# Hybrid block: attention, gated linear attention, conv-gated FFN with RMS norms

A Trainium2 kernel in Tile, and a series of changes to it. Each change is traced through the code, then its result is given.

The kernel cuts the large weight matrices into chunks. For each chunk `split_steps` writes a high half and a low half (tags `wh` and `wl`, but one `slot` tile for a chunk in `o1`), and the matmuls of a chunk run three per product into one of eight PSUM banks. The main loop splits up to two chunks ahead, while generators for attention and gated linear attention advance on `tick`. The feed-forward input product uses seven chunks per group, made from weight and activation blocks and their sums, and the output product collects in eight banks with its last `TAIL` chunks deferred. Tiles come from tagged pools with fixed slot counts (`slot` 14, `t2` 7, `t4` 3, `raw` 4, `wh` 4, `wl` 3). Matmuls and transposes keep program order on the PE through `order`, and tracked reads and writes, with the edges added by `lookup`, `pool` and `in_order`, order the rest.

## The inputs

The reference program's inputs, by name, type and shape:

~~~text
x: float32 [1, 512, 1024]
ln_mix_g: float32 [1, 1024]
w_in: float32 [1, 1024, 5904]
q_norm_g: float32 [1, 64]
k_norm_g: float32 [1, 64]
sinks: float32 [1, 8]
w_gk_up: float32 [1, 16, 512]
b_gk: float32 [1, 512]
gla_norm_g: float32 [1, 256]
w_branch_a: float32 [1, 512, 1024]
w_branch_b: float32 [1, 1024, 1024]
w_out: float32 [1, 1024, 1024]
ln_ffn_g: float32 [1, 1024]
w_ffn_in: float32 [1, 1024, 5632]
conv_w: float32 [1, 3, 2816]
conv_b: float32 [1, 2816]
w_ffn_out: float32 [1, 2816, 1024]
~~~

## The kernel

This version passes the check below. Parts that the changes do not touch are left out, as marked.

~~~python
from contextlib import ExitStack, contextmanager
import concourse.bass as bass
import concourse.tile as tile
from concourse import mybir
from concourse.masks import make_identity
from concourse._compat import with_exitstack
F32 = mybir.dt.float32
F32R = mybir.dt.float32r
U32 = mybir.dt.uint32
AF = mybir.ActivationFunctionType
ALU = mybir.AluOpType
AX = mybir.AxisListType.X
P = 128
S = 512
D = 1024
NB = S // P
KT = D // P
HQ, HKV, DH = 8, 2, 64
HB, DK, DV = 4, 128, 256
RANK = 16
FF = 2816
NF = FF // P
EPS = 1e-6
O_QA, O_KA, O_QB, O_KB, O_VB, O_RB, O_GK, O_GA, O_GB = 0, 512, 768, 1280, 1792, 2816, 3840, 3856, 4880
STAGES = (32, 8, 2, 1)
NEG = -1.0e30
ALL = slice(None)
@with_exitstack
def hybrid_trunk(ctx: ExitStack, tc: tile.TileContext, x, ln_mix_g, w_in, q_norm_g, k_norm_g, sinks, w_gk_up,
# ... lines 30 to 34 left out
    const = ctx.enter_context(tc.tile_pool(name="const", bufs=1))
    wpool = ctx.enter_context(tc.tile_pool(name="wpool", bufs=1))
    apool = ctx.enter_context(tc.tile_pool(name="apool", bufs=1))
    tpool = ctx.enter_context(tc.tile_pool(name="tpool", bufs=1))
    dram = ctx.enter_context(tc.tile_pool(name="dram", bufs=1, space=bass.MemoryType.DRAM))
    spill = dram.tile([S, D], F32, tag="spill", name="spill")
    psum = ctx.enter_context(tc.tile_pool(name="psum", bufs=1, space=bass.MemoryType.PSUM))
    uid = [0]
    def nm(s):
        uid[0] += 1
        return f"{s}_{uid[0]}"
    def ctile(shape, name, dt=F32):
        return const.tile(shape, dt, tag=name, name=name)
    def slot(name, dt=F32):
        return apool.tile([P, 2048], dt, tag="slot", name=nm(name), bufs=14)
    def tmp(shape, name, dt=F32):
        n = 1
        for d in shape[1:]:
            n *= d
        tag, size, bufs = ("t0", 16, 12) if n <= 16 else ("t2", 514, 7) if n <= 514 else ("t4", 1040, 3)
        t = tpool.tile([P, size], dt, tag=tag, name=nm(name), bufs=bufs)[0:shape[0], 0:n]
        if len(shape) == 4:
            return t.rearrange("p (a b c) -> p a b c", a=shape[1], b=shape[2])
        return v3(t, shape[1]) if len(shape) == 3 else t
    def bank(name="ps"):
        return psum.tile([P, 512], F32, tag="ps", name=nm(name), bufs=8)
    def v3(ap, a):
        return ap.rearrange("p (a b) -> p a b", a=a)
    def order(ins):
        return tc.keep_in_program_order(ins)
    def matmul(ps, lhsT, rhs, start, stop, more=False):
        order(nc.tensor.matmul(ps, lhsT, rhs, start=start, stop=stop, skip_group_check=more))
    tabled = []
    def lookup(out, src, func, **kw):
        ins = nc.scalar.activation(out, src, func, **kw).ins
        if tabled:
            tc.add_manual_dep(ins, tabled[-1], mybir.DependencyInfo(
                mybir.DependencyClass.NoSync, mybir.DependencyReason.DATA), reason="lookup")
        tabled.append(ins.name)
    pooled = []
    def pool(ins):
        ins = ins.ins
        if pooled:
            tc.add_manual_dep(ins, pooled[-1], mybir.DependencyInfo(
                mybir.DependencyClass.NoSync, mybir.DependencyReason.DATA), reason="pool")
        pooled.append(ins.name)
    def transpose(ps, src, idn):
        order(nc.tensor.transpose(ps, src, idn))
    @contextmanager
    def in_order():
        traced = nc.cur_bb.bb.instructions
        first = len(traced)
        yield
        prev = {}
        for ins in traced[first:]:
            if ins.engine in prev:
                tc.add_manual_dep(ins, prev[ins.engine], mybir.DependencyInfo(
                    mybir.DependencyClass.NoSync, mybir.DependencyReason.DATA), reason="in_order")
            prev[ins.engine] = ins.name
    clock, streams, done = [0.0], [], set()
    def step(s):
        try:
            s[0] = clock[0] + next(s[1])
        except StopIteration:
            streams.remove(s)
    def tick(us):
        clock[0] += us
        for s in list(streams):
            if s[0] <= clock[0]:
                step(s)
    def spawn(gen):
        streams.append([clock[0], gen])
        return streams[-1]
    def drain(s):
        while s in streams:
            step(s)
    xs = [slot("x01"), slot("x23")]
    xt = [v3(xs[b // 2], 2)[:, b % 2, :] for b in range(NB)]
    nc.sync.dma_start(xt[0], x[0:P, :])
    mix_rows = tmp([KT, P], "mix_rows")
    nc.scalar.dma_start(mix_rows, ln_mix_g[0].rearrange("(k p) -> k p", p=P))
    ident = ctile([P, P], "ident")
# ... lines 117 to 120 left out
    w3 = tmp([P, S], "w3")
    nc.gpsimd.memset(w3, 0.0)
    for i in range(3):
        nc.scalar.dma_start(w3[32 * i:32 * i + RANK, :], w_gk_up[0])
    warm = bank("warm")
    def fill(n):
        for _ in range(n):
            matmul(warm[:, 0:P], ident, ident, True, True)
    fill(7)
    mix_g = ctile([P, KT], "mix_g")
    r_col, r_row = ctile([P, NB], "r_col"), ctile([P, S], "r_row")
    R_CW, R_CB, R_BG, R_GN, R_Q, R_K, NR = 0, 66, 88, 92, 94, 95, 96
# ... lines 133 to 135 left out
    def load_params():
        rows = tmp([P, P], "prm_rows")
        nc.sync.dma_start(rows[R_CW:R_CB, :], conv_w[0].rearrange("w (j p) -> (w j) p", p=P))
        nc.sync.dma_start(rows[R_CB:R_BG, :], conv_b[0].rearrange("(j p) -> j p", p=P))
        nc.sync.dma_start(rows[R_BG:R_GN, :], b_gk[0].rearrange("(j p) -> j p", p=P))
        nc.sync.dma_start(rows[R_GN:R_Q, :], gla_norm_g[0].rearrange("(j p) -> j p", p=P))
        for i in range(2):
            nc.sync.dma_start(rows[R_Q:R_K, i * DH:(i + 1) * DH], q_norm_g)
            nc.sync.dma_start(rows[R_K:NR, i * DH:(i + 1) * DH], k_norm_g)
        nc.sync.dma_start(sink, sinks.broadcast_to([P, HQ]))
        return rows
    def params(rows):
        ps = bank()
        transpose(ps[:, 0:NR], rows[0:NR, :], ident[0:NR, 0:NR])
        nc.vector.tensor_copy(prm, ps[:, 0:NR])
        nc.vector.tensor_scalar_mul(prm[:, R_Q:R_K], prm[:, R_Q:R_K], DH ** -0.5)
    def make_masks():
        low = ctile([P, P], "low")
        nc.gpsimd.memset(low, 1.0)
        nc.gpsimd.affine_select(out=low, in_=low, compare_op=ALU.is_ge, fill=0.0, base=0, pattern=[[-1, P]],
                                channel_multiplier=1)
        upp = ctile([P, P], "upp")
        nc.gpsimd.memset(upp, 1.0)
        nc.gpsimd.affine_select(out=upp, in_=upp, compare_op=ALU.is_ge, fill=0.0, base=0, pattern=[[1, P]],
                                channel_multiplier=-1)
        slow = ctile([P, P], "slow")
        nc.gpsimd.memset(slow, 1.0)
        nc.gpsimd.affine_select(out=slow, in_=slow, compare_op=ALU.is_ge, fill=0.0, base=-1, pattern=[[-1, P]],
                                channel_multiplier=1)
        for L in STAGES:
            per = 4 if L > 1 else 2
            ng = P // (per * L)
            m = ctile([P, per - 1, ng], f"smask{L}")
            nc.gpsimd.memset(m, 1.0)
            for j in range(per - 1):
                nc.gpsimd.affine_select(out=m[:, j, :], in_=m[:, j, :], compare_op=ALU.is_ge, fill=0.0, base=-j * L,
                                        pattern=[[-per * L, ng]], channel_multiplier=1)
                nc.gpsimd.affine_select(out=m[:, j, :], in_=m[:, j, :], compare_op=ALU.is_ge, fill=0.0,
                                        base=(j + 1) * L - 1, pattern=[[per * L, ng]], channel_multiplier=-1)
            mask[L] = m
        mask.update(low=low, upp=upp, slow=slow)
    units, chunks = [], []
    def unit(loads, shape):
        units.append((loads, shape, []))
        return len(units) - 1
    def chunk(u, sl, shape, mm):
        chunks.append((u, sl, shape, mm))
    loaded = {}
    def load(u):
        if u in loaded or u >= len(units):
            return
        loads, shape, _ = units[u]
        n = shape[0] * shape[1]
        t = wpool.tile([P, 2048], F32, tag="raw", name=nm("raw"), bufs=4)[:, :n]
        t = v3(t, shape[0])
        for dst, src in loads:
            nc.sync.dma_start(t[:, dst[0], dst[1]], src)
        loaded[u] = t
    split, o1 = {}, []
    def do_split(i):
        if i not in split and i < len(chunks):
            run(split_steps(i))
    def split_steps(i):
        u, sl, shape, _ = chunks[i]
        if callable(sl):
            assert sl(False)
        for uu in range(u, u + 3 if i > 1 else 2):
            load(uu)
        n = shape[0] * shape[1]
        src = sl(True) if callable(sl) else loaded[u][:, sl[0], sl[1]]
        if i in o1:
            t = slot("wo1", F32R)
            h, l = t[:, 0:n], t[:, D:D + n]
        else:
            h, l = (wpool.tile([P, 1088], F32R, tag=t, name=nm(t), bufs=n_)[:, :n] for t, n_ in (("wh", 4), ("wl", 3)))
        split[i] = h, l = [t.rearrange("p (a b) -> p a b", a=shape[0]) for t in (h, l)]
        half = shape[0] // 2 if i < 2 else shape[0]
        for k in range(0, shape[0], half):
            k = slice(k, k + half)
            if i == 0:
                nc.vector.tensor_copy(h[:, k], src[:, k])
            else:
                nc.scalar.copy(h[:, k], src[:, k])
            nc.vector.tensor_sub(l[:, k], src[:, k], h[:, k].bitcast(F32))
            yield
    def mm3(ps, lh, ll, rh, rl, first, last, more=False):
        matmul(ps, lh, rh, first, False, more)
        matmul(ps, lh, rl, False, False, more)
        matmul(ps, ll, rh, False, last, more)
    def rstd(ss, n, scale, name, r=None):
        t = tmp([P, n], name + "_v")
        nc.vector.tensor_scalar(t, ss, scale, EPS, ALU.mult, ALU.add)
        r = tmp([P, n], name + "_r") if r is None else r
        nc.gpsimd.tensor_tensor(r, t, neghalf[:, 0:n], ALU.pow)
        return r
    class Halves:
        def __init__(self, pair):
            self.pair = pair
        def __getitem__(self, sl):
            p, k, t = sl
            return self.pair[k // 4][p, k % 4, t]
    def act_pair(tag):
        return [Halves([v3(slot(tag + part, F32R), 4) for _ in range(2)]) for part in "hl"]
    def norm(src, gain, out):
        ss = tmp([P, 1], "nss")
        nc.scalar.activation(out, src, AF.Square, accum_out=ss)
        r = rstd(ss, 1, 1.0 / D, "n")
        nc.vector.scalar_tensor_tensor(out, src, r, gain, ALU.mult, ALU.mult)
    def mix_steps(b):
        tok = slice(b * P, (b + 1) * P)
        pss = [bank() for _ in range(2)]
        tiles = [(k, pss[k // 4][:, k % 4 * P:(k % 4 + 1) * P], mix_g[:, k:k + 1]) for k in range(KT)]
        for k, ps, _ in tiles:
            transpose(ps, xt[b][:, k * P:(k + 1) * P], ident)
# ... lines 250 to 258 left out
    def mix_norm(b):
        ss, sq = tmp([P, 1], "nss"), tmp([P, D], "t4a")
        if b == 2:
            nc.vector.scalar_tensor_tensor(sq, xt[b], 1.0, xt[b], ALU.mult, ALU.mult, accum_out=ss)
        else:
            nc.scalar.activation(sq, xt[b], AF.Square, accum_out=ss)
        rstd(ss, 1, 1.0 / D, "n", r_col[:, b:b + 1])
    AOP = ("a11", "a12", "a22", "s1", "s2", "s3", "s4")
    aop, araw = {}, []
    def aop_tiles(names):
        for n in names:
            t = slot(n, F32R)
            aop[n] = [v3(t[:, 1024 * i:1024 * (i + 1)], 4) for i in range(2)]
    def part(n, src, c):
        h, l = (t[:, :, c] for t in aop[n])
        nc.scalar.copy(h, src)
        nc.vector.tensor_sub(l, src, h.bitcast(F32))
    def transpose_steps(h, b):
        if b % 2 == 0:
            t = slot(f"araw{b // 2}")
            araw.append([v3(t[:, 1024 * i:1024 * (i + 1)], 4) for i in range(2)])
        c = slice(b % 2 * P, (b % 2 + 1) * P)
        pss = [bank() for _ in range(2)]
        for half, ps in enumerate(pss):
            for i in range(4):
                k = 4 * half + i
                transpose(ps[:, i * P:(i + 1) * P], h[:, k * P:(k + 1) * P], ident)
        yield
        for half, ps in enumerate(pss):
            if b < 2:
                part(AOP[half], v3(ps, 4), c)
            nc.scalar.copy(araw[b // 2][half][:, :, c], v3(ps, 4))
    def sums(b):
        c = slice(b % 2 * P, (b % 2 + 1) * P)
        (a11, a12), (a21, a22) = ([t[:, :, c] for t in q] for q in araw)
        s3, s1, s2, s4 = (tmp([P, 4, P], n) for n in ("s3", "s1", "s2", "s4"))
        nc.vector.tensor_sub(s3, a21, a11)
        part("s3", s3, c)
        nc.vector.tensor_sub(s1, a21, a22)
        part("s1", s1, c)
        nc.vector.tensor_sub(s2, a11, s1)
        part("s2", s2, c)
        nc.gpsimd.tensor_sub(s4, a12, s2)
        part("a22", a22, c)
        part("s4", s4, c)
    def run(steps):
        for _ in steps:
            pass
    hT = act_pair("act")
    st = {}
    def tok_major(act, key, ncols, kts, first, last, evac):
        def mm(i):
            H, L = act()
            if first:
                st[key] = [bank() for _ in range(NB)]
            wh, wl = split[i]
            for j, k in enumerate(kts):
                for b in range(NB):
                    sl = (slice(None), k, slice(b * P, (b + 1) * P))
                    f, l_ = first and j == 0, last and j == len(kts) - 1
                    ps = st[key][b][:, 0:ncols]
                    mm3(ps, H[sl], L[sl], wh[:, j, :], wl[:, j, :], f, l_)
                    if l_:
                        evac(b, ps)
                    tick(3 * ncols / 2400)
            if last:
                done.add(key)
        return mm
    def col_major(act, kt, evac, ncol=1, toks=None):
        def mm(i):
            H, L = act()
            wh, wl = split[i]
            for c in range(ncol):
                ps = bank()
                for t0, t1 in toks or ((0, S),):
                    for k in range(kt):
                        w = slice(c * P, (c + 1) * P)
                        mm3(ps[:, t0:t1], wh[:, k, w], wl[:, k, w], H[:, k, t0:t1], L[:, k, t0:t1], k == 0,
                            k == kt - 1)
                        if k == kt - 1 and t1 == S:
                            evac(c, ps)
                        tick(3 * (t1 - t0) / 2400)
        return mm
    def win(c0, c1, k0=0, k1=KT, w=w_in):
        return w.rearrange("(k p) c -> p k c", p=P)[:, k0:k1, c0:c1]
    act_h = lambda: hT
# ... lines 345 to 349 left out
    def kvg(b, half, parts=(0, 1, 2)):
        if (half, parts[0]) == (0, 0):
            st["kvg", b] = bank()[:, 0:272]
        for part in parts:
            act, w = hT[part == 2], split[half][part == 1]
            for k in range(4):
                matmul(st["kvg", b], act[:, 4 * half + k, b * P:(b + 1) * P], w[:, k, :], half + part + k == 0,
                       half + part + k == 6)
    def kvg_out(b):
        nc.scalar.mul(zk[:, b, :], st["kvg", b], r_col[:, b:b + 1])
    def tok_group(act, key, w, c0, evac):
        for u2 in range(2):
            u = unit([((ALL, ALL), win(c0, c0 + 512, 4 * u2, 4 * u2 + 4, w))], (4, 512))
            for c in range(2):
                k0 = 4 * u2 + 2 * c
                chunk(u, (slice(2 * c, 2 * c + 2), slice(0, 512)), (2, 512),
                      tok_major(act, key, 512, (k0, k0 + 1), k0 == 0, k0 == 6, evac))
    def col_group(act, w, c0, ntile, evac):
        for j in range(0, ntile, 2):
            u = unit([((ALL, ALL), win(c0 + j * P, c0 + (j + 2) * P, 0, KT, w))], (KT, 256))
            for c in range(2):
                chunk(u, (slice(0, KT), slice(c * P, (c + 1) * P)), (KT, P),
                      col_major(act, KT, lambda _, ps, j=j + c: evac(j, ps)))
    zqs = []
    def zq(b):
        if not zqs:
            zqs.append(v3(slot("zq"), NB))
        return zqs[0][:, b, :]
    tok_group(act_h, "qa", w_in, O_QA, lambda b, ps: nc.scalar.mul(zq(b), ps, r_col[:, b:b + 1]))
    qk = []
    def qk_evac(which):
        def f(j, ps):
            if not qk:
                qk.extend(v3(slot("qk"), 2 * HB) for _ in range(2))
            for pair in range(2):
                o, t = qk[pair][:, HB * which + j, :], slice(256 * pair, 256 * pair + 256)
                if which == 0:
                    nc.vector.scalar_tensor_tensor(o, ps[:, t], DK ** -0.5, r_row[:, t], ALU.mult, ALU.mult)
                else:
                    nc.vector.tensor_tensor(o, ps[:, t], r_row[:, t], ALU.mult)
        return f
# ... lines 391 to 393 left out
    def vb(b):
        if not vb_s:
            vb_s.extend((slot("vb01"), slot("vb23")))
        return v3(vb_s[b // 2], 2)[:, b % 2, :]
    for half in range(2):
        tok_group(act_h, f"vb{half}", w_in, O_VB + 512 * half,
                  lambda b, ps, half=half: nc.scalar.mul(vb(b)[:, half * 512:(half + 1) * 512], ps, r_col[:, b:b + 1]))
    gates = {}
    def gate(which, j):
        key = (which, j // 4)
        if key not in gates:
            gates[key] = v3(slot(f"gate{which}"), 4)
        return gates[key][:, j % 4, :]
    def gate_evac(which):
        def f(j, ps):
            g = gate(which, j)
            nc.vector.tensor_tensor(g, ps, r_row, ALU.mult)
            if which == "a":
                lookup(g, g, AF.Sigmoid)
        return f
    col_group(act_h, w_in, O_GA, KT, gate_evac("a"))
    yaT, ybT, mT = [], [], []
    n_a = len(chunks)
    for j in range(0, KT, 4):
        u = unit([((ALL, ALL), win(j * P, (j + 4) * P, 0, 4, w_a))], (4, 512))
        for c in range(2):
            def evac_a(c2, ps, j=j + 2 * c):
                g = gate("a", j + c2)
                nc.vector.tensor_tensor(g, ps, g, ALU.mult)
            chunk(u, (slice(0, 4), slice(c * 256, (c + 1) * 256)), (4, 256), col_major(lambda: yaT, 4, evac_a, 2))
    col_group(act_h, w_in, O_GB, KT, gate_evac("b"))
    n_rb0 = len(chunks)
    def rb_evac(half):
        def f(b, ps):
            y = vb(b)[:, half * 512:(half + 1) * 512]
            s = tmp([P, 512], "t2a")
            r = r_col[:, b:b + 1]
            lookup(s, ps, AF.Sigmoid, scale=r)
            nc.vector.scalar_tensor_tensor(s, ps, r, s, ALU.mult, ALU.mult)
            nc.vector.tensor_tensor(y, y, s, ALU.mult)
        return f
    for half in range(2):
        tok_group(act_h, f"rb{half}", w_in, O_RB + 512 * half, rb_evac(half))
    n_rb = len(chunks)
    def evac_b(j, ps):
        if not mT:
            for n in ("mh", "ml"):
                mT.append([v3(slot(n, F32R), 4) for _ in range(2)])
        H, L = (m[j // 4][:, j % 4, :] for m in mT)
        g = gate("b", j)
        nc.vector.tensor_tensor(g, ps, g, ALU.mult)
        nc.vector.tensor_tensor(g, g, gate("a", j), ALU.add)
        nc.scalar.copy(H, g)
        nc.vector.tensor_sub(L, g, H.bitcast(F32))
    def branch_first(i):
        if i < n_rb + 2:
            return
        pss = [bank() for _ in range(3)]
        for half in range(2):
            if half:
                drain(busy["yb"])
            H, L = ybT[half]
            for c, ps in enumerate(pss):
                wh, wl = split[n_rb + c]
                for k in range(4):
                    kk = 4 * half + k
                    mm3(ps, wh[:, kk, :], wl[:, kk, :], H[:, k, :], L[:, k, :], kk == 0, kk == KT - 1)
                    tick(3 * S / 2400)
                if half:
                    evac_b(c, ps)
    act_y = lambda: (Halves([ybT[0][0], ybT[1][0]]), Halves([ybT[0][1], ybT[1][1]]))
    for j in range(0, KT, 2):
        u = unit([((ALL, ALL), win(j * P, (j + 2) * P, 0, KT, w_b))], (KT, 256))
        for c in range(2):
            chunk(u, (slice(0, KT), slice(c * P, (c + 1) * P)), (KT, P), branch_first if j + c < 3 else
                  col_major(act_y, KT, lambda _, ps, j=j + c: evac_b(j, ps)))
    x1s = []
    def x1(b):
        return v3(x1s[b // 2], 2)[:, b % 2, :]
    act_m = lambda: (Halves(mT[0]), Halves(mT[1]))
    def out_evac(b, ps):
        y = x1(b)[:, 0:512]
        nc.vector.tensor_tensor(y, ps, y, ALU.add)
    tok_group(act_m, "o0", w_o, 0, out_evac)
    n_o0 = len(chunks)
    for u2 in range(2):
        u = unit([((ALL, ALL), win(512, 1024, 4 * u2, 4 * u2 + 4, w_o))], (4, 512))
        for c in range(2):
            o1.append(len(chunks))
            def mm_o1(i, end=len(o1) == 4):
                if not end:
                    return
                H, L = act_m()
                for b in range(NB):
                    ps = bank()
                    for k in range(KT):
                        wh, wl = (t[:, k % 2, :] for t in split[o1[k // 2]])
                        sl = (slice(None), k, slice(b * P, (b + 1) * P))
                        mm3(ps, H[sl], L[sl], wh, wl, k == 0, k == KT - 1)
                        if b and k == 5:
                            run(transpose_steps(h, b - 1))
                    y = x1(b)[:, 512:1024]
                    nc.vector.tensor_tensor(y, ps, y, ALU.add)
                    h = tmp([P, D], "h2")
                    norm(x1(b), st["g2"], h)
                    nc.sync.dma_start(spill[b * P:(b + 1) * P, :], x1(b))
                    do_split(i + 1 + b)
                st["h2"] = h
            chunk(u, (slice(2 * c, 2 * c + 2), slice(0, 512)), (2, 512), mm_o1)
    n_o = len(chunks)
    gT_s = []
    def gT(j):
        while len(gT_s) <= j // 4:
            gT_s.append(v3(slot("gT"), 4))
        return gT_s[j // 4][:, j % 4, :]
    def ffn_group(j):
        rows = w_fi.rearrange("(k p) c -> p k c", p=P)
        ca, cu = (slice(o + j * P, o + (j + 2) * P) for o in (0, FF))
        lo, hi = slice(0, 4), slice(4, 8)
        u1 = unit([((lo, ALL), rows[:, lo, ca]), ((hi, ALL), rows[:, lo, cu])], (KT, 256))
        u2 = unit([((lo, ALL), rows[:, hi, cu]), ((hi, ALL), rows[:, hi, ca])], (KT, 256))
        B = {}
        q = lambda u, h: loaded[u][:, h, :]
        add = lambda *a: pool(nc.gpsimd.tensor_add(*a))
        def sums_for(p):
            if not B:
                load(u1)
                load(u2)
                B.update(b11=q(u1, lo), b12=q(u1, hi), b22=q(u2, lo), b21=q(u2, hi))
            after = {"t2": "b11", "t4": "t1"}.get(p)
            if p in have:
                return True
            if after and at[after] not in split:
                return False
            have.add(p)
            if p == "t3":
                if not t1s:
                    t = slot("t1")
                    t1s.extend(v3(t[:, 1024 * i:1024 * (i + 1)], 4) for i in range(2))
                B["t1"] = t1s[j // 2 % 2]
                add(B["t1"], B["b11"], B["b12"])
                add(B["b12"], B["b12"], B["b22"])
            elif p == "t2":
                add(B["b11"], B["t1"], B["b22"])
            elif p == "t4":
                add(B["t1"], B["b11"], B["b21"])
            return True
        B_OF = {"a11": "b11", "s3": "t3", "s1": "t1", "s2": "t2", "a12": "b21", "a22": "t4", "s4": "b22"}
        place = {"t3": "b12", "t2": "b11", "t4": "t1"}
        at, have = {}, set()
        G = {}
        def mm_of(a):
            def mm(i):
                if a in ("a12", "s4"):
                    ps, new = G["a11" if a == "a12" else "s1"], False
                else:
                    ps, new = bank(), True
                    G[a] = ps
                (H, L), (wh, wl) = aop[a], split[i]
                for c in range(2):
                    o, w = ps[:, 256 * c:256 * (c + 1)], slice(c * P, (c + 1) * P)
                    for k in range(4):
                        mm3(o, wh[:, k, w], wl[:, k, w], H[:, k, :], L[:, k, :], new and c + k == 0,
                            (c, k) == (1, 3), not new)
                evac(a)
            return mm
        def evac(a):
            two = lambda t: v3(t, 2)
            gj = gT2(j)
            if a == "a11":
                G["v"] = tmp([P, S], "v")
                nc.scalar.copy(G["v"], G[a])
                G["a"] = tmp([P, 2, S + 2], "conva")
                pool(nc.gpsimd.memset(G["a"][:, :, 0:2], 0.0))
            elif a == "s2":
                nc.vector.tensor_sub(G["v"], G["s2"], G["v"])
                G["w"] = tmp([P, S], "w")
                nc.vector.tensor_add(G["w"], G["s3"], G["v"])
                nc.vector.tensor_add(gj[:, :, 256:S], two(G["s1"]), two(G["w"]))
            elif a == "a12":
                nc.scalar.copy(G["a"][:, :, 2:258], two(G["a11"]))
            elif a == "a22":
                A = G["a"]
                nc.vector.tensor_sub(A[:, :, 258:S + 2], two(G["a22"]), two(G["w"]))
                G["t"] = []
                for c in range(2):
                    t = tmp([P, S], "t2a")
                    col = lambda w: prm[:, R_CW + w * NF + j + c:R_CW + w * NF + j + c + 1]
                    nc.scalar.activation(t, A[:, c, 2:S + 2], AF.Identity,
                                         bias=prm[:, R_CB + j + c:R_CB + j + c + 1], scale=col(2))
                    nc.vector.scalar_tensor_tensor(t, A[:, c, 1:S + 1], col(1), t, ALU.mult, ALU.add)
                    nc.vector.scalar_tensor_tensor(t, A[:, c, 0:S], col(0), t, ALU.mult, ALU.add)
                    lookup(t, t, AF.Silu)
                    G["t"].append(t)
            elif a == "s4":
                nc.vector.tensor_add(gj[:, :, 0:256], two(G["s1"]), two(G["v"]))
                for c, t in enumerate(G["t"]):
                    pool(nc.gpsimd.tensor_mul(gj[:, c, :], gj[:, c, :], t))
        def add_chunk(a):
            p = B_OF[a]
            at[p] = len(chunks)
            chunk(u2, lambda ready: B[place.get(p, p)] if ready else sums_for(p), (4, 256), mm_of(a))
        return add_chunk
    t1s = []
    def gT2(j):
        gT(j)
        return gT_s[j // 4][:, j % 4:j % 4 + 2, :]
    SEQ = ("a11", "s3", "s1", "s2", "a12", "a22", "s4")
    first = [ffn_group(j) for j in (0, 2)]
    for a in ("a11", "a12"):
        for f in first:
            f(a)
    for f in first:
        for a in SEQ:
            if a not in ("a11", "a12"):
                f(a)
    for j in range(4, NF, 2):
        f = ffn_group(j)
        for a in SEQ:
            f(a)
    n_fi = len(chunks)
    fo_act = []
    def fo_split(j):
        if j < 2:
            H, L = tmp([P, S], "gh", F32R), tmp([P, S], "gl", F32R)
        else:
            if j == 2:
                fo_act.extend(act_pair("act"))
            H, L = (t[:, j % KT, :] for t in fo_act)
        nc.scalar.copy(H, gT(j))
        nc.vector.tensor_sub(L, gT(j), H.bitcast(F32))
        return H, L
    TAIL = 3
    fo = {}
    def fo_mm(i, j, b, half, wh, wl, H, L):
        ps = st["fo"][b][half]
        t, w = slice(b * P, (b + 1) * P), slice(half * 512, (half + 1) * 512)
        matmul(ps, H[:, t], wh[:, 0, w], start=j == 0, stop=False)
        matmul(ps, H[:, t], wl[:, 0, w], start=False, stop=False)
        matmul(ps, L[:, t], wh[:, 0, w], start=False, stop=j == NF - 1)
    early = {}
    def fo_chunk(j):
        def mm(i):
            if j == 0:
                st["fo"] = [[bank() for _ in range(2)] for _ in range(NB)]
            fo[j] = (i, j) + (split[i], early.pop(j, None) or fo_split(j))
            if j < NF - TAIL:
                for b in range(NB):
                    for half in range(2):
                        fo_mm(i, j, b, half, *split[i], *fo[j][3])
            elif j == NF - 1:
                for b in range(NB):
                    for half in range(2):
                        for jj in range(NF - TAIL, NF):
                            ii, _, (wh, wl), (H, L) = fo[jj]
                            fo_mm(ii, jj, b, half, wh, wl, H, L)
                        w = slice(half * 512, (half + 1) * 512)
                        o = tmp([P, 512], "t2a")
                        nc.vector.tensor_tensor(o, st["fo"][b][half], x1(b)[:, w], ALU.add)
                        nc.sync.dma_start(out[b * P:(b + 1) * P, w], o)
        return mm
    for j in range(0, NF, 2):
        u = unit([((ALL, ALL), w_fo.rearrange("(k p) c -> p k c", p=P)[:, j:j + 2, :])], (2, D))
        for c in range(2):
            chunk(u, (slice(c, c + 1), slice(0, D)), (1, D), fo_chunk(j + c))
    gla = {}
    def gla_gates():
        yield 1
        params(gla.pop("rows"))
        rb = tmp([P, NB, P], "rb")
        nc.vector.tensor_copy(rb, r_col.unsqueeze(2).broadcast_to([P, NB, P]))
        ps = bank()
        for b in range(NB):
            transpose(ps[:, b * P:(b + 1) * P], rb[:, b, :], ident)
        nc.vector.tensor_copy(r_row, ps)
        Bc = gla["B"] = v3(slot("bc"), HB)
        g3, keep = tmp([P, NB, P], "g3"), tmp([P, S], "keep")
        nc.gpsimd.memset(g3, 0.0)
        for i in range(3):
            nc.gpsimd.tensor_copy(g3[:, :, 32 * i:32 * i + RANK], zk[:, :, 256:272])
        nc.gpsimd.memset(keep, 1.0)
        nc.gpsimd.memset(v3(keep, NB)[:, :, 0:1], 0.0)
        wst, gst = tmp([P, S], "wst", F32R), tmp([P, S], "gst", F32R)
        nc.scalar.copy(wst, w3)
        nc.vector.tensor_sub(wst[32:64, :], w3[32:64, :], wst[32:64, :].bitcast(F32))
        yield 2
        ps = bank()
        for b in range(NB):
            transpose(ps[:, b * P:(b + 1) * P], g3[:, b, :], ident)
        nc.scalar.copy(gst, ps)
        nc.vector.tensor_sub(gst[64:96, :], ps[64:96, :], gst[64:96, :].bitcast(F32))
        yield 3
        ms = []
        for h in range(HB):
            ps = bank()
            matmul(ps, wst[:, h * DK:(h + 1) * DK], gst, True, True)
            bias = prm[:, R_BG + h:R_BG + h + 1]
            m = tmp([P, S], "t2b")
            nc.scalar.activation(Bc[:, h, :], ps, AF.Abs, bias=bias)
            nc.vector.tensor_scalar(m, ps, bias, 0.0, ALU.add, ALU.min)
            ms.append(m)
            yield 0.7
        lookup(Bc, Bc, AF.Exp, scale=-1.0)
        lookup(Bc, Bc, AF.Ln, bias=1.0)
        yield 2
        for h, m in enumerate(ms):
            nc.vector.tensor_tensor(m, m, Bc[:, h, :], ALU.subtract)
            nc.vector.tensor_tensor_scan(Bc[:, h, :], keep, m, 0.0, ALU.mult, ALU.add)
            yield 2
    def gla_stream():
# ... lines 704 to 706 left out
        def parts(n):
            t2 = slice(n % 2 * P, (n % 2 + 1) * P)
            return gla["B"][:, :, n * P:(n + 1) * P], qk[n // 2][:, 0:HB, t2], qk[n // 2][:, HB:2 * HB, t2]
        def stage(n, L):
# ... lines 711 to 714 left out
            Q = [tmp([P, 2, 192], "stQ") for _ in range(2)]
            if L > 1:
                K = tmp([P, HB, P], "stK")
# ... lines 718 to 721 left out
            else:
                K = kn
# ... lines 724 to 743 left out
        def prefetch(i):
            if i < len(seq):
                ahead[i] = stage(*seq[i])
        prefetch(0)
        yield 8
        for n in range(NB):
            Bn, qn, kn = parts(n)
            Bl = Bn[:, :, P - 1:P]
            A = As[n % 2]
# ... lines 753 to 828 left out
    def yb_transpose(half):
        ybT.append([v3(slot(s, F32R), 4) for s in ("ybh", "ybl")])
        H, L = ybT[half]
# ... lines 832 to 855 left out
    def attn_stream():
# ... lines 857 to 940 left out
        H, L = yaT
        for k in range(4):
            src = zqs[0].rearrange("p b (k t) -> p k b t", k=4)[:, k, :, :]
            nc.scalar.copy(v3(H[:, k, :], NB), src)
            nc.vector.tensor_sub(v3(L[:, k, :], NB), src, v3(H[:, k, :], NB).bitcast(F32))
            yield 1
        done.add("attn")
    def gate_sigmoids():
        for key in (("b", 0), ("b", 1)):
            for j in range(4):
                g = gates[key][:, j, :]
                lookup(g, g, AF.Sigmoid)
                yield 2
    load(0)
    nc.sync.dma_start(xt[1], x[P:2 * P, :])
    load(1)
    for b in range(2, NB):
        nc.sync.dma_start(xt[b], x[b * P:(b + 1) * P, :])
    t = [mix_steps(b) for b in range(NB)]
    w = [split_steps(i) for i in range(2)]
    def go(*steps):
        for g in steps:
            next(g)
    with in_order():
        ps = bank()
        transpose(ps[:, 0:KT], mix_rows[0:KT, 0:P], ident[0:KT, 0:KT])
        nc.vector.tensor_copy(mix_g, ps[:, 0:KT])
        go(t[0], t[0], w[0], w[0], t[0], t[0])
        fill(3)
# ... lines 970 to 992 left out
        kvg(3, 1)
        kvg_out(3)
        make_masks()
    busy = {}
    for i in range(len(chunks)):
        if i < 2:
            continue
        for k in range(3):
            do_split(i + k)
        for k in range(3, 6):
            if i + k < len(chunks) and callable(chunks[i + k][1]):
                chunks[i + k][1](False)
        if i == 2:
            gla["rows"] = load_params()
            busy["gates"] = spawn(gla_gates())
        if i == n_o0 - 4:
            x1s.extend((slot("x1a"), slot("x1b")))
            for b in range(NB):
                nc.sync.dma_start(x1(b), x[b * P:(b + 1) * P, :])
            st["g2"] = tmp([P, D], "g2")
            nc.sync.dma_start(st["g2"], ln_ffn_g.broadcast_to([P, D]))
        if i == n_o0:
            aop_tiles(AOP[:2])
        if i == n_o:
            aop_tiles(AOP[2:])
            sums(2)
        if i == n_o + 2:
            run(transpose_steps(st["h2"], NB - 1))
            sums(3)
        if i == n_fi - 3:
            early[0] = fo_split(0)
        if i == n_fi + 2:
            x1s[:] = [slot("x1c"), slot("x1d")]
            for b in range(NB):
                nc.sync.dma_start(x1(b), spill[b * P:(b + 1) * P, :])
        if i == n_a:
            drain(busy["attn"])
            if "gla" not in busy:
                busy["gla"] = spawn(gla_stream())
        if i == n_rb0 + 3:
            drain(busy["gla"])
            spawn(gate_sigmoids())
        if i == n_rb - 4:
            busy["yb"] = spawn(yb_transpose(0))
        if i == n_rb:
            drain(busy["yb"])
            busy["yb"] = spawn(yb_transpose(1))
        chunks[i][3](i)
        if "qa" in done and "attn" not in busy:
            drain(busy["gates"])
            busy["attn"] = spawn(attn_stream())
        if "vb0" in done and "gla" not in busy and busy["attn"] not in streams:
            drain(busy["gates"])
            busy["gla"] = spawn(gla_stream())
_INS = ["x", "ln_mix_g", "w_in", "q_norm_g", "k_norm_g", "sinks", "w_gk_up", "b_gk", "gla_norm_g", "w_branch_a",
        "w_branch_b", "w_out", "ln_ffn_g", "w_ffn_in", "conv_w", "conv_b", "w_ffn_out"]
_OUTS = [((1, 512, 1024), "float32")]
def kernel(**inputs):
    import numpy as _np
    import concourse.bacc as _bacc
    import concourse.tile as _tile
    from concourse import mybir as _mybir
    from concourse.bass_utils import run_bass_kernel_spmd as _run
    nc = _bacc.Bacc("TRN2", target_bir_lowering=False, num_devices=1)
    arrays, args = {}, []
    for name in _INS:
        a = _np.ascontiguousarray(inputs[name])
        arrays[f"in_{name}_dram"] = a
        args.append(nc.dram_tensor(f"in_{name}_dram", a.shape, _mybir.dt.from_np(a.dtype), kind="ExternalInput").ap())
    for i, (shape, dtype) in enumerate(_OUTS):
        dt = _mybir.dt.from_np(_np.dtype(dtype))
        args.append(nc.dram_tensor(f"out_{i}_dram", shape, dt, kind="ExternalOutput").ap())
# ... lines 1065 to 1069 left out
~~~

## The check

Each version is built for the chip and then run in the instruction-level simulator with its race detector on. The run must end, and the outputs must be finite and agree with the reference within bounds. A version can fail by a data race (a PSUM bank conflict among them), a semaphore race, a deadlock, NaN or inf, wrong values, a read of memory that it has not written, or a refusal by the build. The simulator fills memory that was never written with NaN and refuses most reads of bytes that still belong to an earlier tile. Tile gives a tile its slot at its first write; tiles of one tag take their slots in the order in which the code first writes them, while other ready work may be reordered; a deadlock over slots is found when the kernel is built.

## Change 1, to the kernel above

~~~diff
--- before.py
+++ after.py
@@ -71,13 +71,6 @@
             tc.add_manual_dep(ins, tabled[-1], mybir.DependencyInfo(
                 mybir.DependencyClass.NoSync, mybir.DependencyReason.DATA), reason="lookup")
         tabled.append(ins.name)
-    pooled = []
-    def pool(ins):
-        ins = ins.ins
-        if pooled:
-            tc.add_manual_dep(ins, pooled[-1], mybir.DependencyInfo(
-                mybir.DependencyClass.NoSync, mybir.DependencyReason.DATA), reason="pool")
-        pooled.append(ins.name)
     def transpose(ps, src, idn):
         order(nc.tensor.transpose(ps, src, idn))
     @contextmanager
@@ -198,7 +191,7 @@
     def split_steps(i):
         u, sl, shape, _ = chunks[i]
         if callable(sl):
-            assert sl(False)
+            sl(False)
         for uu in range(u, u + 3 if i > 1 else 2):
             load(uu)
         n = shape[0] * shape[1]
@@ -514,33 +507,22 @@
         u2 = unit([((lo, ALL), rows[:, hi, cu]), ((hi, ALL), rows[:, hi, ca])], (KT, 256))
         B = {}
         q = lambda u, h: loaded[u][:, h, :]
-        add = lambda *a: pool(nc.gpsimd.tensor_add(*a))
+        add = nc.gpsimd.tensor_add
         def sums_for(p):
             if not B:
                 load(u1)
                 load(u2)
                 B.update(b11=q(u1, lo), b12=q(u1, hi), b22=q(u2, lo), b21=q(u2, hi))
-            after = {"t2": "b11", "t4": "t1"}.get(p)
-            if p in have:
-                return True
-            if after and at[after] not in split:
-                return False
-            have.add(p)
             if p == "t3":
-                if not t1s:
-                    t = slot("t1")
-                    t1s.extend(v3(t[:, 1024 * i:1024 * (i + 1)], 4) for i in range(2))
-                B["t1"] = t1s[j // 2 % 2]
+                B["t1"] = tmp([P, 4, 256], "t1")
                 add(B["t1"], B["b11"], B["b12"])
                 add(B["b12"], B["b12"], B["b22"])
             elif p == "t2":
                 add(B["b11"], B["t1"], B["b22"])
             elif p == "t4":
-                add(B["t1"], B["b11"], B["b21"])
-            return True
+                add(B["b11"], B["b11"], B["b21"])
         B_OF = {"a11": "b11", "s3": "t3", "s1": "t1", "s2": "t2", "a12": "b21", "a22": "t4", "s4": "b22"}
-        place = {"t3": "b12", "t2": "b11", "t4": "t1"}
-        at, have = {}, set()
+        place = {"t3": "b12", "t2": "b11", "t4": "b11"}
         G = {}
         def mm_of(a):
             def mm(i):
@@ -564,7 +546,7 @@
                 G["v"] = tmp([P, S], "v")
                 nc.scalar.copy(G["v"], G[a])
                 G["a"] = tmp([P, 2, S + 2], "conva")
-                pool(nc.gpsimd.memset(G["a"][:, :, 0:2], 0.0))
+                nc.gpsimd.memset(G["a"][:, :, 0:2], 0.0)
             elif a == "s2":
                 nc.vector.tensor_sub(G["v"], G["s2"], G["v"])
                 G["w"] = tmp([P, S], "w")
@@ -588,13 +570,11 @@
             elif a == "s4":
                 nc.vector.tensor_add(gj[:, :, 0:256], two(G["s1"]), two(G["v"]))
                 for c, t in enumerate(G["t"]):
-                    pool(nc.gpsimd.tensor_mul(gj[:, c, :], gj[:, c, :], t))
+                    nc.gpsimd.tensor_mul(gj[:, c, :], gj[:, c, :], t)
         def add_chunk(a):
             p = B_OF[a]
-            at[p] = len(chunks)
             chunk(u2, lambda ready: B[place.get(p, p)] if ready else sums_for(p), (4, 256), mm_of(a))
         return add_chunk
-    t1s = []
     def gT2(j):
         gT(j)
         return gT_s[j // 4][:, j % 4:j % 4 + 2, :]
@@ -631,12 +611,11 @@
         matmul(ps, H[:, t], wh[:, 0, w], start=j == 0, stop=False)
         matmul(ps, H[:, t], wl[:, 0, w], start=False, stop=False)
         matmul(ps, L[:, t], wh[:, 0, w], start=False, stop=j == NF - 1)
-    early = {}
     def fo_chunk(j):
         def mm(i):
             if j == 0:
                 st["fo"] = [[bank() for _ in range(2)] for _ in range(NB)]
-            fo[j] = (i, j) + (split[i], early.pop(j, None) or fo_split(j))
+            fo[j] = (i, j) + (split[i], fo_split(j))
             if j < NF - TAIL:
                 for b in range(NB):
                     for half in range(2):
@@ -999,9 +978,6 @@
             continue
         for k in range(3):
             do_split(i + k)
-        for k in range(3, 6):
-            if i + k < len(chunks) and callable(chunks[i + k][1]):
-                chunks[i + k][1](False)
         if i == 2:
             gla["rows"] = load_params()
             busy["gates"] = spawn(gla_gates())
@@ -1019,8 +995,6 @@
         if i == n_o + 2:
             run(transpose_steps(st["h2"], NB - 1))
             sums(3)
-        if i == n_fi - 3:
-            early[0] = fo_split(0)
         if i == n_fi + 2:
             x1s[:] = [slot("x1c"), slot("x1d")]
             for b in range(NB):
~~~

The change removes the `pool` ordering and the look-ahead calls of `sums_for` and `fo_split`, takes `t1` from `tmp` per group, and writes `t4` into `b11`. Two things are to be checked: whether every reader of the `t2` sum in `b11` comes before the `t4` sum overwrites it, and whether the three `t4`-tag slots serve `t1`, `conva`, `h2` and `g2` in the order of their first writes.

`do_split` splits each feed-forward chunk once, in chunk order, and in every group `a11` precedes `s3`, `s1`, `s2` and then `a22`. The `s2` split traces `add(B["b11"], B["t1"], B["b22"])`, then the copy and subtraction that read it. The `a22` split traces `add(B["b11"], B["b11"], B["b21"])` later, so the tracked dependency holds this overwrite behind both readers, and it still adds `b21` to the `t2` sum.

Tag `t4` has three slots, from `i == n_o0 - 4` on first written by `g2`, four `h2`, `conva` at `n_o` and `n_o + 1`, then `t1` in the split of `n_o + 4`, traced at `i == n_o + 2`. Transposes in the next `b` release each earlier `h2`, and the last `norm` releases `g2`, so both `conva` fit. `t1` then waits for the last `h2`, whose transposes stand right behind chunk `n_o + 1` on the PE and need nothing from `t1`. The next group's `t1` reuses that slot after the `t2` add. Later groups' writes of `t1` are traced after the preceding `a22` has read its `conva`.

Verdict: it passes the check.

Result: the version passed the check.

## Change 2, on top of change 1

~~~diff
--- before.py
+++ after.py
@@ -62,8 +62,8 @@
         return ap.rearrange("p (a b) -> p a b", a=a)
     def order(ins):
         return tc.keep_in_program_order(ins)
-    def matmul(ps, lhsT, rhs, start, stop, more=False):
-        order(nc.tensor.matmul(ps, lhsT, rhs, start=start, stop=stop, skip_group_check=more))
+    def matmul(ps, lhsT, rhs, start, stop):
+        order(nc.tensor.matmul(ps, lhsT, rhs, start=start, stop=stop))
     tabled = []
     def lookup(out, src, func, **kw):
         ins = nc.scalar.activation(out, src, func, **kw).ins
@@ -200,7 +200,7 @@
             t = slot("wo1", F32R)
             h, l = t[:, 0:n], t[:, D:D + n]
         else:
-            h, l = (wpool.tile([P, 1088], F32R, tag=t, name=nm(t), bufs=n_)[:, :n] for t, n_ in (("wh", 4), ("wl", 3)))
+            h, l = (wpool.tile([P, 1088], F32R, tag="w", name=nm(t), bufs=7)[:, :n] for t in ("wh", "wl"))
         split[i] = h, l = [t.rearrange("p (a b) -> p a b", a=shape[0]) for t in (h, l)]
         half = shape[0] // 2 if i < 2 else shape[0]
         for k in range(0, shape[0], half):
@@ -211,10 +211,10 @@
                 nc.scalar.copy(h[:, k], src[:, k])
             nc.vector.tensor_sub(l[:, k], src[:, k], h[:, k].bitcast(F32))
             yield
-    def mm3(ps, lh, ll, rh, rl, first, last, more=False):
-        matmul(ps, lh, rh, first, False, more)
-        matmul(ps, lh, rl, False, False, more)
-        matmul(ps, ll, rh, False, last, more)
+    def mm3(ps, lh, ll, rh, rl, first, last):
+        matmul(ps, lh, rh, first, False)
+        matmul(ps, lh, rl, False, False)
+        matmul(ps, ll, rh, False, last)
     def rstd(ss, n, scale, name, r=None):
         t = tmp([P, n], name + "_v")
         nc.vector.tensor_scalar(t, ss, scale, EPS, ALU.mult, ALU.add)
@@ -439,9 +439,9 @@
         nc.scalar.copy(H, g)
         nc.vector.tensor_sub(L, g, H.bitcast(F32))
     def branch_first(i):
-        if i < n_rb + 2:
+        if i < n_rb + 3:
             return
-        pss = [bank() for _ in range(3)]
+        pss = [bank() for _ in range(4)]
         for half in range(2):
             if half:
                 drain(busy["yb"])
@@ -458,7 +458,7 @@
     for j in range(0, KT, 2):
         u = unit([((ALL, ALL), win(j * P, (j + 2) * P, 0, KT, w_b))], (KT, 256))
         for c in range(2):
-            chunk(u, (slice(0, KT), slice(c * P, (c + 1) * P)), (KT, P), branch_first if j + c < 3 else
+            chunk(u, (slice(0, KT), slice(c * P, (c + 1) * P)), (KT, P), branch_first if j < 4 else
                   col_major(act_y, KT, lambda _, ps, j=j + c: evac_b(j, ps)))
     x1s = []
     def x1(b):
@@ -508,19 +508,22 @@
         B = {}
         q = lambda u, h: loaded[u][:, h, :]
         add = nc.gpsimd.tensor_add
-        def sums_for(p):
-            if not B:
-                load(u1)
-                load(u2)
-                B.update(b11=q(u1, lo), b12=q(u1, hi), b22=q(u2, lo), b21=q(u2, hi))
-            if p == "t3":
-                B["t1"] = tmp([P, 4, 256], "t1")
-                add(B["t1"], B["b11"], B["b12"])
-                add(B["b12"], B["b12"], B["b22"])
-            elif p == "t2":
-                add(B["b11"], B["t1"], B["b22"])
-            elif p == "t4":
-                add(B["b11"], B["b11"], B["b21"])
+        def src(p):
+            def f(ready):
+                if not B:
+                    load(u1)
+                    load(u2)
+                    B.update(b11=q(u1, lo), b12=q(u1, hi), b22=q(u2, lo), b21=q(u2, hi))
+                    B["t1"] = tmp([P, 4, 256], "t1")
+                    add(B["t1"], B["b11"], B["b12"])
+                    add(B["b12"], B["b12"], B["b22"])
+                if ready:
+                    return B[p]
+                if p == "t2":
+                    add(B["b11"], B["t1"], B["b22"])
+                elif p == "t4":
+                    add(B["b11"], B["b11"], B["b21"])
+            return f
         B_OF = {"a11": "b11", "s3": "t3", "s1": "t1", "s2": "t2", "a12": "b21", "a22": "t4", "s4": "b22"}
         place = {"t3": "b12", "t2": "b11", "t4": "b11"}
         G = {}
@@ -535,8 +538,7 @@
                 for c in range(2):
                     o, w = ps[:, 256 * c:256 * (c + 1)], slice(c * P, (c + 1) * P)
                     for k in range(4):
-                        mm3(o, wh[:, k, w], wl[:, k, w], H[:, k, :], L[:, k, :], new and c + k == 0,
-                            (c, k) == (1, 3), not new)
+                        mm3(o, wh[:, k, w], wl[:, k, w], H[:, k, :], L[:, k, :], new and c + k == 0, k == 3)
                 evac(a)
             return mm
         def evac(a):
@@ -573,7 +575,9 @@
                     nc.gpsimd.tensor_mul(gj[:, c, :], gj[:, c, :], t)
         def add_chunk(a):
             p = B_OF[a]
-            chunk(u2, lambda ready: B[place.get(p, p)] if ready else sums_for(p), (4, 256), mm_of(a))
+            f = src(p)
+            g = lambda ready: B[place.get(p, p)] if ready else f(False)
+            chunk(u2, g, (4, 256), mm_of(a))
         return add_chunk
     def gT2(j):
         gT(j)
@@ -603,7 +607,7 @@
         nc.scalar.copy(H, gT(j))
         nc.vector.tensor_sub(L, gT(j), H.bitcast(F32))
         return H, L
-    TAIL = 3
+    TAIL = 4
     fo = {}
     def fo_mm(i, j, b, half, wh, wl, H, L):
         ps = st["fo"][b][half]
~~~

The change pools `wh` and `wl` under one tag of seven buffers, widens `branch_first` and `TAIL` to four chunks, forms `t1` at a group's first split, and alters matmul group flags. Two things are to be checked: whether seven `w` slots hold all halves that four deferred chunks keep live, and whether the three `t4`-tag slots can serve `t1` beside `g2` and `h2`.

`branch_first` returns while `i < n_rb + 3`, so chunks `n_rb` to `n_rb + 3` keep both halves until the fourth: 4 × 2 = 8 tiles under tag `w`, against `bufs=7`. Each split writes `wh` before `wl`, so the eighth is the `wl` of `n_rb + 3`, written by `nc.vector.tensor_sub`. In half 0 the loop over `pss` reaches `c` = 3, where the third matmul of `mm3` reads that `wl`.

The other seven tiles are all read again in half 1. Matmuls keep program order, so half 1 stands behind the `c` = 3 matmul, that matmul behind the eighth tile, and the eighth tile behind a slot that only half 1 releases. The blocked subtraction also pins its `raw` source, so later loads stall.

`g2`, and two `t1` written in the splits of `n_o` and `n_o + 1`, fill the three `t4` slots before the first `h2`. That shortage lies at chunk `n_o - 1`, which is `n_rb + 15`, and the 8 against 7 of `TAIL = 4` lies later still. The PE stops before either.

Verdict: it deadlocks.

Result: the version deadlocked.

~~~text
DeadlockException: Deadlock detected!
Tile raw_511_3305 (needed by I-3306, InstDMACopy from kernel.py::185) is waiting for a slot of tag 'raw' of pool 'wpool' (bufs=4); all of that tag's slots are held by raw_463_2947, raw_478_3051, raw_487_3127, raw_492_3137.
Tile wl_491_3134 (needed by I-3136, InstTensorTensor from kernel.py::212) is waiting for a slot of tag 'w' of pool 'wpool' (bufs=7); all of that tag's slots are held by wh_479_3053, wh_481_3083, wh_488_3129, wh_490_3133, wl_480_3054, wl_482_3084, wl_489_3130.
If the tiles on a line above must be live at the same time, raise bufs= for their tag or give some of them another tag.
  line 1043, in kernel: with _tile.TileContext(nc) as tc:
~~~

## Change 3, on top of change 1

~~~diff
--- before.py
+++ after.py
@@ -62,8 +62,8 @@
         return ap.rearrange("p (a b) -> p a b", a=a)
     def order(ins):
         return tc.keep_in_program_order(ins)
-    def matmul(ps, lhsT, rhs, start, stop, more=False):
-        order(nc.tensor.matmul(ps, lhsT, rhs, start=start, stop=stop, skip_group_check=more))
+    def matmul(ps, lhsT, rhs, start, stop):
+        order(nc.tensor.matmul(ps, lhsT, rhs, start=start, stop=stop))
     tabled = []
     def lookup(out, src, func, **kw):
         ins = nc.scalar.activation(out, src, func, **kw).ins
@@ -211,10 +211,10 @@
                 nc.scalar.copy(h[:, k], src[:, k])
             nc.vector.tensor_sub(l[:, k], src[:, k], h[:, k].bitcast(F32))
             yield
-    def mm3(ps, lh, ll, rh, rl, first, last, more=False):
-        matmul(ps, lh, rh, first, False, more)
-        matmul(ps, lh, rl, False, False, more)
-        matmul(ps, ll, rh, False, last, more)
+    def mm3(ps, lh, ll, rh, rl, first, last):
+        matmul(ps, lh, rh, first, False)
+        matmul(ps, lh, rl, False, False)
+        matmul(ps, ll, rh, False, last)
     def rstd(ss, n, scale, name, r=None):
         t = tmp([P, n], name + "_v")
         nc.vector.tensor_scalar(t, ss, scale, EPS, ALU.mult, ALU.add)
@@ -439,9 +439,9 @@
         nc.scalar.copy(H, g)
         nc.vector.tensor_sub(L, g, H.bitcast(F32))
     def branch_first(i):
-        if i < n_rb + 2:
+        if i < n_rb + 3:
             return
-        pss = [bank() for _ in range(3)]
+        pss = [bank() for _ in range(4)]
         for half in range(2):
             if half:
                 drain(busy["yb"])
@@ -458,7 +458,7 @@
     for j in range(0, KT, 2):
         u = unit([((ALL, ALL), win(j * P, (j + 2) * P, 0, KT, w_b))], (KT, 256))
         for c in range(2):
-            chunk(u, (slice(0, KT), slice(c * P, (c + 1) * P)), (KT, P), branch_first if j + c < 3 else
+            chunk(u, (slice(0, KT), slice(c * P, (c + 1) * P)), (KT, P), branch_first if j < 4 else
                   col_major(act_y, KT, lambda _, ps, j=j + c: evac_b(j, ps)))
     x1s = []
     def x1(b):
@@ -508,19 +508,22 @@
         B = {}
         q = lambda u, h: loaded[u][:, h, :]
         add = nc.gpsimd.tensor_add
-        def sums_for(p):
-            if not B:
-                load(u1)
-                load(u2)
-                B.update(b11=q(u1, lo), b12=q(u1, hi), b22=q(u2, lo), b21=q(u2, hi))
-            if p == "t3":
-                B["t1"] = tmp([P, 4, 256], "t1")
-                add(B["t1"], B["b11"], B["b12"])
-                add(B["b12"], B["b12"], B["b22"])
-            elif p == "t2":
-                add(B["b11"], B["t1"], B["b22"])
-            elif p == "t4":
-                add(B["b11"], B["b11"], B["b21"])
+        def src(p):
+            def f(ready):
+                if not B:
+                    load(u1)
+                    load(u2)
+                    B.update(b11=q(u1, lo), b12=q(u1, hi), b22=q(u2, lo), b21=q(u2, hi))
+                    B["t1"] = tmp([P, 4, 256], "t1")
+                    add(B["t1"], B["b11"], B["b12"])
+                    add(B["b12"], B["b12"], B["b22"])
+                if ready:
+                    return B[p]
+                if p == "t2":
+                    add(B["b11"], B["t1"], B["b22"])
+                elif p == "t4":
+                    add(B["b11"], B["b11"], B["b21"])
+            return f
         B_OF = {"a11": "b11", "s3": "t3", "s1": "t1", "s2": "t2", "a12": "b21", "a22": "t4", "s4": "b22"}
         place = {"t3": "b12", "t2": "b11", "t4": "b11"}
         G = {}
@@ -535,8 +538,7 @@
                 for c in range(2):
                     o, w = ps[:, 256 * c:256 * (c + 1)], slice(c * P, (c + 1) * P)
                     for k in range(4):
-                        mm3(o, wh[:, k, w], wl[:, k, w], H[:, k, :], L[:, k, :], new and c + k == 0,
-                            (c, k) == (1, 3), not new)
+                        mm3(o, wh[:, k, w], wl[:, k, w], H[:, k, :], L[:, k, :], new and c + k == 0, k == 3)
                 evac(a)
             return mm
         def evac(a):
@@ -573,7 +575,9 @@
                     nc.gpsimd.tensor_mul(gj[:, c, :], gj[:, c, :], t)
         def add_chunk(a):
             p = B_OF[a]
-            chunk(u2, lambda ready: B[place.get(p, p)] if ready else sums_for(p), (4, 256), mm_of(a))
+            f = src(p)
+            g = lambda ready: B[place.get(p, p)] if ready else f(False)
+            chunk(u2, g, (4, 256), mm_of(a))
         return add_chunk
     def gT2(j):
         gT(j)
@@ -603,7 +607,7 @@
         nc.scalar.copy(H, gT(j))
         nc.vector.tensor_sub(L, gT(j), H.bitcast(F32))
         return H, L
-    TAIL = 3
+    TAIL = 4
     fo = {}
     def fo_mm(i, j, b, half, wh, wl, H, L):
         ps = st["fo"][b][half]
~~~

The change widens `branch_first` and `TAIL` to four chunks, forms `t1` and the `b12` sum at a group's first split, and drops `skip_group_check`, with stop at each `k == 3`. Two things are to be checked: whether the three `t4`-tag slots can serve `t1` while `g2` and `h2` are needed, and whether the three `wl` slots cover every low half that four deferred chunks keep live.

`g2` is first written at `i == n_o0 - 4`. `f(False)` writes `t1` at a group's first split, and the splits of `n_o` and `n_o + 1` are traced at `i` = `n_o - 2` and `n_o - 1`, before the last `mm_o1` runs. These three tiles fill tag `t4`. All four `norm` calls read `g2`, and each `t1` is read by its `s1` split, chunk `n_o + 5` or `n_o + 10`, so the first `h2` has no slot. This is a fault at chunk `n_o - 1`, which is `n_rb + 15`.

The PE must first pass chunk `n_rb + 3`. `branch_first` returns for three chunks and runs at the fourth, so four `wl` tiles are live against three slots. In half 0 the `c` = 3 `mm3` reads the fourth `wl`. That tile waits for one of the first three, which half 1 reads again, and program order puts half 1 behind the `c` = 3 matmul. The circle closes there, twelve chunks before `h2` matters. `TAIL = 4` asks for four `wl` again, later.

Verdict: it deadlocks.

Result: the version deadlocked.

~~~text
DeadlockException: Deadlock detected!
Tile raw_511_3305 (needed by I-3306, InstDMACopy from kernel.py::185) is waiting for a slot of tag 'raw' of pool 'wpool' (bufs=4); all of that tag's slots are held by raw_463_2947, raw_478_3051, raw_487_3127, raw_492_3137.
Tile wh_493_3139 (needed by I-3141, InstTensorCopy from kernel.py::211) is waiting for a slot of tag 'wh' of pool 'wpool' (bufs=4); all of that tag's slots are held by wh_479_3053, wh_481_3083, wh_488_3129, wh_490_3133.
Tile wl_491_3134 (needed by I-3136, InstTensorTensor from kernel.py::212) is waiting for a slot of tag 'wl' of pool 'wpool' (bufs=3); all of that tag's slots are held by wl_480_3054, wl_482_3084, wl_489_3130.
If the tiles on a line above must be live at the same time, raise bufs= for their tag or give some of them another tag.
[cut]
~~~

## Change 4, on top of change 1

~~~diff
--- before.py
+++ after.py
@@ -62,8 +62,8 @@
         return ap.rearrange("p (a b) -> p a b", a=a)
     def order(ins):
         return tc.keep_in_program_order(ins)
-    def matmul(ps, lhsT, rhs, start, stop, more=False):
-        order(nc.tensor.matmul(ps, lhsT, rhs, start=start, stop=stop, skip_group_check=more))
+    def matmul(ps, lhsT, rhs, start, stop):
+        order(nc.tensor.matmul(ps, lhsT, rhs, start=start, stop=stop))
     tabled = []
     def lookup(out, src, func, **kw):
         ins = nc.scalar.activation(out, src, func, **kw).ins
@@ -211,10 +211,10 @@
                 nc.scalar.copy(h[:, k], src[:, k])
             nc.vector.tensor_sub(l[:, k], src[:, k], h[:, k].bitcast(F32))
             yield
-    def mm3(ps, lh, ll, rh, rl, first, last, more=False):
-        matmul(ps, lh, rh, first, False, more)
-        matmul(ps, lh, rl, False, False, more)
-        matmul(ps, ll, rh, False, last, more)
+    def mm3(ps, lh, ll, rh, rl, first, last):
+        matmul(ps, lh, rh, first, False)
+        matmul(ps, lh, rl, False, False)
+        matmul(ps, ll, rh, False, last)
     def rstd(ss, n, scale, name, r=None):
         t = tmp([P, n], name + "_v")
         nc.vector.tensor_scalar(t, ss, scale, EPS, ALU.mult, ALU.add)
@@ -535,8 +535,7 @@
                 for c in range(2):
                     o, w = ps[:, 256 * c:256 * (c + 1)], slice(c * P, (c + 1) * P)
                     for k in range(4):
-                        mm3(o, wh[:, k, w], wl[:, k, w], H[:, k, :], L[:, k, :], new and c + k == 0,
-                            (c, k) == (1, 3), not new)
+                        mm3(o, wh[:, k, w], wl[:, k, w], H[:, k, :], L[:, k, :], new and c + k == 0, k == 3)
                 evac(a)
             return mm
         def evac(a):
@@ -603,7 +602,7 @@
         nc.scalar.copy(H, gT(j))
         nc.vector.tensor_sub(L, gT(j), H.bitcast(F32))
         return H, L
-    TAIL = 3
+    TAIL = 4
     fo = {}
     def fo_mm(i, j, b, half, wh, wl, H, L):
         ps = st["fo"][b][half]
~~~

The change drops `skip_group_check` from the matmul helpers, sets stop at `k == 3` for both column halves in `mm_of`, and raises `TAIL` from three to four. Two things are to be checked: whether `a12` and `s4` may accumulate without start into banks whose groups were stopped, and whether the `wl` buffers hold the low halves of all chunks deferred to `j == NF - 1`.

In `mm_of` only `new and c + k == 0` sets start, so `a11` and `s1` clear their bank once, and `a12` and `s4` write there without start. The Trainium skill's page "PSUM — Partial Sum Buffer" states that such a matmul adds where the written bit is set, that the mark of a group's last matmul has no observable effect, and that VectorE and ScalarE do not change the bits. The copy of `G["a11"]` in between leaves the partial sum in place, so the added stops alter no value on the chip.

With `NF` = 22 and `TAIL = 4`, chunks `j` = 18, 19, 20 and 21 run no matmul until `j == NF - 1`. Each has a `wl`, four against three slots, so the `wl` of 21 waits for 18, 19 or 20. The deferred loop puts `jj` innermost. Its first pass, `b` = 0 and `half` = 0, needs the `wl` of 21 for its second matmul of `jj` = 21, while the other seven passes still read the first three. Matmuls keep program order, so those passes stand behind the blocked one and no `wl` slot is released.

Verdict: it deadlocks.

Result: the version deadlocked.

~~~text
DeadlockException: Deadlock detected!
Tile wl_961_7006 (needed by I-7008, InstTensorTensor from kernel.py::212) is waiting for a slot of tag 'wl' of pool 'wpool' (bufs=3); all of that tag's slots are held by wl_955_6940, wl_957_6970, wl_959_7000.
If the tiles on a line above must be live at the same time, raise bufs= for their tag or give some of them another tag.
  line 1038, in kernel: with _tile.TileContext(nc) as tc:
~~~

## Change 5, to the kernel above

~~~diff
--- before.py
+++ after.py
@@ -632,11 +632,16 @@
         matmul(ps, H[:, t], wl[:, 0, w], start=False, stop=False)
         matmul(ps, L[:, t], wh[:, 0, w], start=False, stop=j == NF - 1)
     early = {}
+    def fo_ready(j):
+        for jj in range(j + 1):
+            if jj < NF and jj not in early and jj not in fo:
+                early[jj] = fo_split(jj)
     def fo_chunk(j):
         def mm(i):
             if j == 0:
                 st["fo"] = [[bank() for _ in range(2)] for _ in range(NB)]
-            fo[j] = (i, j) + (split[i], early.pop(j, None) or fo_split(j))
+            fo_ready(j + 2)
+            fo[j] = (i, j) + (split[i], early.pop(j))
             if j < NF - TAIL:
                 for b in range(NB):
                     for half in range(2):
~~~

The change adds `fo_ready`, which makes each `fo_chunk` prepare the activation splits up to two chunks ahead and then take its own from `early`. Two things are to be checked: whether `early.pop(j)` finds exactly one entry for every `j`, and whether the `act` tiles get slots at their earlier first write and each `j % KT` place is rewritten only after its matmuls have read it.

`early[0]` is set at `i == n_fi - 3`. At chunk `j`, `fo_ready(j + 2)` meets indices below `j` in `fo`, finds `j` and `j + 1` in `early`, and splits `j + 2`; at `j` = 0 it splits 1 and 2. From `j` = 20, `jj < NF` with `NF` = 22 adds nothing. Each index is split once, and `early.pop(j)` takes one entry.

Before chunk `n_fi` the 14 buffers of tag `slot` hold six `gT`, seven `aop` tiles and `t1`. New first writes are two `act` tiles by `fo_split(2)`, then `x1c` and `x1d` at `n_fi + 2`, then two `act` tiles by `fo_split(4)`: six. Matmuls of chunks `n_fi - 7` to `n_fi - 1` are the last readers of the seven `aop` tiles and precede every `fo_mm` on the PE, so seven slots come free without any later tile. The `gh` and `gl` of index 1 now come at chunk `n_fi`; ahead of them `v`, `w`, two `t2a` and the pair of index 0 take six of the seven `t2` slots, and `w` is free once `evac("a22")` has read it.

From `j` = 8 on, place `(j + 2) % 8` last held index `j - 6`, whose matmuls were traced at chunk `j - 6`, and the tracked dependency holds the rewrite behind them. The deferred 19, 20 and 21 use places 3, 4 and 5, which no later index takes.

Verdict: it passes the check.

Result: the version passed the check.

## Change 6, on top of change 1

~~~diff
--- before.py
+++ after.py
@@ -62,8 +62,8 @@
         return ap.rearrange("p (a b) -> p a b", a=a)
     def order(ins):
         return tc.keep_in_program_order(ins)
-    def matmul(ps, lhsT, rhs, start, stop, more=False):
-        order(nc.tensor.matmul(ps, lhsT, rhs, start=start, stop=stop, skip_group_check=more))
+    def matmul(ps, lhsT, rhs, start, stop):
+        order(nc.tensor.matmul(ps, lhsT, rhs, start=start, stop=stop))
     tabled = []
     def lookup(out, src, func, **kw):
         ins = nc.scalar.activation(out, src, func, **kw).ins
@@ -211,10 +211,10 @@
                 nc.scalar.copy(h[:, k], src[:, k])
             nc.vector.tensor_sub(l[:, k], src[:, k], h[:, k].bitcast(F32))
             yield
-    def mm3(ps, lh, ll, rh, rl, first, last, more=False):
-        matmul(ps, lh, rh, first, False, more)
-        matmul(ps, lh, rl, False, False, more)
-        matmul(ps, ll, rh, False, last, more)
+    def mm3(ps, lh, ll, rh, rl, first, last):
+        matmul(ps, lh, rh, first, False)
+        matmul(ps, lh, rl, False, False)
+        matmul(ps, ll, rh, False, last)
     def rstd(ss, n, scale, name, r=None):
         t = tmp([P, n], name + "_v")
         nc.vector.tensor_scalar(t, ss, scale, EPS, ALU.mult, ALU.add)
@@ -508,19 +508,22 @@
         B = {}
         q = lambda u, h: loaded[u][:, h, :]
         add = nc.gpsimd.tensor_add
-        def sums_for(p):
-            if not B:
-                load(u1)
-                load(u2)
-                B.update(b11=q(u1, lo), b12=q(u1, hi), b22=q(u2, lo), b21=q(u2, hi))
-            if p == "t3":
-                B["t1"] = tmp([P, 4, 256], "t1")
-                add(B["t1"], B["b11"], B["b12"])
-                add(B["b12"], B["b12"], B["b22"])
-            elif p == "t2":
-                add(B["b11"], B["t1"], B["b22"])
-            elif p == "t4":
-                add(B["b11"], B["b11"], B["b21"])
+        def src(p):
+            def f(ready):
+                if not B:
+                    load(u1)
+                    load(u2)
+                    B.update(b11=q(u1, lo), b12=q(u1, hi), b22=q(u2, lo), b21=q(u2, hi))
+                    B["t1"] = tmp([P, 4, 256], "t1")
+                    add(B["t1"], B["b11"], B["b12"])
+                    add(B["b12"], B["b12"], B["b22"])
+                if ready:
+                    return B[p]
+                if p == "t2":
+                    add(B["b11"], B["t1"], B["b22"])
+                elif p == "t4":
+                    add(B["b11"], B["b11"], B["b21"])
+            return f
         B_OF = {"a11": "b11", "s3": "t3", "s1": "t1", "s2": "t2", "a12": "b21", "a22": "t4", "s4": "b22"}
         place = {"t3": "b12", "t2": "b11", "t4": "b11"}
         G = {}
@@ -535,8 +538,7 @@
                 for c in range(2):
                     o, w = ps[:, 256 * c:256 * (c + 1)], slice(c * P, (c + 1) * P)
                     for k in range(4):
-                        mm3(o, wh[:, k, w], wl[:, k, w], H[:, k, :], L[:, k, :], new and c + k == 0,
-                            (c, k) == (1, 3), not new)
+                        mm3(o, wh[:, k, w], wl[:, k, w], H[:, k, :], L[:, k, :], new and c + k == 0, k == 3)
                 evac(a)
             return mm
         def evac(a):
@@ -573,7 +575,9 @@
                     nc.gpsimd.tensor_mul(gj[:, c, :], gj[:, c, :], t)
         def add_chunk(a):
             p = B_OF[a]
-            chunk(u2, lambda ready: B[place.get(p, p)] if ready else sums_for(p), (4, 256), mm_of(a))
+            f = src(p)
+            g = lambda ready: B[place.get(p, p)] if ready else f(False)
+            chunk(u2, g, (4, 256), mm_of(a))
         return add_chunk
     def gT2(j):
         gT(j)
@@ -603,7 +607,7 @@
         nc.scalar.copy(H, gT(j))
         nc.vector.tensor_sub(L, gT(j), H.bitcast(F32))
         return H, L
-    TAIL = 3
+    TAIL = 4
     fo = {}
     def fo_mm(i, j, b, half, wh, wl, H, L):
         ps = st["fo"][b][half]
~~~

The change replaces `sums_for` by `src`, which forms `t1` and the `b12` sum at a group's first split, drops `skip_group_check`, sets stop at each `k == 3`, and raises `TAIL` to four. Two things are to be checked: whether the `wl` slots hold the low halves of all deferred tail chunks, and whether the three `t4`-tag slots can serve the earlier `t1` beside `g2` and `h2`.

`TAIL = 4` defers chunks `n_fi + 18` to `n_fi + 21`, and each keeps a `wl` until `j == NF - 1`: four against three slots. That is a fault, but it stands on the PE after the feed-forward input chunks and after `mm_o1` at `n_o - 1`, where the order of tag `t4` decides first.

`g2` is written at `i == n_o0 - 4`. The splits of `n_o` and `n_o + 1`, traced at `i` = `n_o - 2` and `n_o - 1`, now each write a `t1`. The three `t4` slots are full when `mm_o1` reaches its first `h2`.

`g2` is still read by all four `norm` calls, the first of which writes that `h2`. The first `t1` is read by the `s1` split, chunk `n_o + 5`, which needs a `wh` slot; the four are held by `n_o` to `n_o + 3`. Those are released by matmuls that program order puts behind the transposes of the first `h2`. The second `t1` waits for `n_o + 10`, later still. So `h2` waits for a slot that only work behind `h2` can release.

Verdict: it deadlocks.

Result: the version deadlocked.

~~~text
DeadlockException: Deadlock detected!
Tile raw_551_3599 (needed by I-3600, InstDMACopy from kernel.py::185) is waiting for a slot of tag 'raw' of pool 'wpool' (bufs=4); all of that tag's slots are held by raw_537_3511, raw_540_3572, raw_546_3586, raw_547_3589.
Tile wh_603_3885 (needed by I-3887, InstTensorCopy from kernel.py::211) is waiting for a slot of tag 'wh' of pool 'wpool' (bufs=4); all of that tag's slots are held by wh_548_3592, wh_553_3605, wh_575_3747, wh_585_3799.
Tile wl_586_3800 (needed by I-3802, InstTensorTensor from kernel.py::212) is waiting for a slot of tag 'wl' of pool 'wpool' (bufs=3); all of that tag's slots are held by wl_549_3593, wl_554_3606, wl_576_3748.
[cut]
~~~
